# Precompute the Strassen-style weight sums for the down projection during the attention head loop and stage them in DRAM scratch

A Trainium2 kernel in raw Bass, reviewed for correctness before it was run.

## The reference

~~~python
import jax, jax.numpy as jnp
from jax import lax
import numpy as np
D_MODEL = 2048
BATCH = 1
SEQ = 512
DEPTH = 1
CHUNK = 64
N_MIXERS = 2
HEAD_DIM = 128
N_HEADS = D_MODEL // HEAD_DIM
Q_BLOCK = 128
POOL_WINDOWS = (2, 4, 8, 16)
N_POOL_GROUPS = len(POOL_WINDOWS)
POOL_GROUP = D_MODEL // N_POOL_GROUPS
D_FF = -(-8 * D_MODEL // (3 * 256)) * 256
N_FOX_LAYERS = (DEPTH + N_MIXERS - 1) // N_MIXERS
N_POOL_LAYERS = DEPTH // N_MIXERS
RMS_EPS = 1e-6
NEG_INF = -1e30
kernel_name = "fox_pool_hybrid_encoder"
def rmsnorm(x, g):
    xf = x.astype(jnp.float32)
    y = xf * lax.rsqrt(jnp.mean(xf * xf, axis=-1, keepdims=True) + RMS_EPS)
    return (y * g.astype(jnp.float32)).astype(x.dtype)
def forgetting_attention(h, w_in, b_f, g_q, g_k, w_out):
    B, S, D = h.shape
    proj = jnp.einsum('bsd,de->bse', h, w_in)
    q = proj[..., :D].reshape(B, S, N_HEADS, HEAD_DIM)
    k = proj[..., D:2 * D].reshape(B, S, N_HEADS, HEAD_DIM)
    v = proj[..., 2 * D:3 * D].reshape(B, S, N_HEADS, HEAD_DIM)
    f_logit = proj[..., 3 * D:]
    q = rmsnorm(q, g_q)
    k = rmsnorm(k, g_k)
    log_f = jax.nn.log_sigmoid((f_logit + b_f).astype(jnp.float32))
    c = jnp.cumsum(log_f, axis=1).transpose(0, 2, 1)
    nb = S // Q_BLOCK
    q_blocks = q.reshape(B, nb, Q_BLOCK, N_HEADS, HEAD_DIM).transpose(1, 0, 2, 3, 4)
    c_blocks = c.reshape(B, N_HEADS, nb, Q_BLOCK).transpose(2, 0, 1, 3)
    starts = jnp.arange(nb) * Q_BLOCK
    k_pos = jnp.arange(S)
    scale = HEAD_DIM ** -0.5
    def block(args):
        qb, cb, start = args
        s = jnp.einsum('bqhd,bkhd->bhqk', qb, k).astype(jnp.float32) * scale
        s = s + (cb[..., :, None] - c[..., None, :])
        q_pos = start + jnp.arange(Q_BLOCK)
        s = jnp.where(q_pos[:, None] >= k_pos[None, :], s, NEG_INF)
        p = jax.nn.softmax(s, axis=-1).astype(v.dtype)
        return jnp.einsum('bhqk,bkhd->bqhd', p, v)
    o = lax.map(block, (q_blocks, c_blocks, starts))
    o = o.transpose(1, 0, 2, 3, 4).reshape(B, S, D)
    return jnp.einsum('bsd,de->bse', o, w_out)
def multiscale_pool(h, w, b, scale):
    B, S, D = h.shape
    hf = h.astype(jnp.float32)
    cs = jnp.concatenate([jnp.zeros((B, 1, D), jnp.float32), jnp.cumsum(hf, axis=1)], axis=1)
    t = jnp.arange(S)
    means = []
    for g, win in enumerate(POOL_WINDOWS):
        csg = cs[..., g * POOL_GROUP:(g + 1) * POOL_GROUP]
        lo = jnp.maximum(t + 1 - win, 0)
        cnt = (t + 1 - lo).astype(jnp.float32)
        means.append((csg[:, t + 1] - csg[:, lo]) / cnt[None, :, None])
    y = (jnp.concatenate(means, axis=-1) - hf).astype(h.dtype)
    y = jnp.einsum('bsgc,gce->bsge', y.reshape(B, S, N_POOL_GROUPS, POOL_GROUP), w).reshape(B, S, D)
    return (y + b) * scale
def swiglu(h, w_gu, w_down):
    gu = jnp.einsum('bsd,df->bsf', h, w_gu)
    gate, up = gu[..., :D_FF], gu[..., D_FF:]
    return jnp.einsum('bsf,fd->bsd', jax.nn.silu(gate) * up, w_down)
def setup_inputs(seed: int = 0) -> dict:
    key = jax.random.key(seed)
    ks = jax.random.split(key, 13)
    f32 = jnp.float32
    D = D_MODEL
    x = jax.random.normal(ks[0], (BATCH, SEQ, D), f32)
    mix_norm_g = 1.0 + 0.02 * jax.random.normal(ks[1], (DEPTH, D), f32)
    ffn_norm_g = 1.0 + 0.02 * jax.random.normal(ks[2], (DEPTH, D), f32)
    fox_w_in = jax.random.normal(ks[3], (N_FOX_LAYERS, D, 3 * D + N_HEADS), f32) * D ** -0.5
    fox_b_f = 2.0 + 0.5 * jax.random.normal(ks[4], (N_FOX_LAYERS, N_HEADS), f32)
    fox_q_norm_g = 1.0 + 0.02 * jax.random.normal(ks[5], (N_FOX_LAYERS, HEAD_DIM), f32)
    fox_k_norm_g = 1.0 + 0.02 * jax.random.normal(ks[6], (N_FOX_LAYERS, HEAD_DIM), f32)
    fox_w_out = jax.random.normal(ks[7], (N_FOX_LAYERS, D, D), f32) * D ** -0.5
    pool_w = jax.random.normal(ks[8], (N_POOL_LAYERS, N_POOL_GROUPS, POOL_GROUP, POOL_GROUP), f32) * POOL_GROUP ** -0.5
    pool_b = 0.01 * jax.random.normal(ks[9], (N_POOL_LAYERS, D), f32)
    pool_scale = 1.0 + 0.02 * jax.random.normal(ks[10], (N_POOL_LAYERS, D), f32)
    ffn_w_gate_up = jax.random.normal(ks[11], (DEPTH, D, 2 * D_FF), f32) * D ** -0.5
    ffn_w_down = jax.random.normal(ks[12], (DEPTH, D_FF, D), f32) * D_FF ** -0.5
    return {"x": x, "mix_norm_g": mix_norm_g, "ffn_norm_g": ffn_norm_g,
            "fox_w_in": fox_w_in, "fox_b_f": fox_b_f, "fox_q_norm_g": fox_q_norm_g,
            "fox_k_norm_g": fox_k_norm_g, "fox_w_out": fox_w_out,
            "pool_w": pool_w, "pool_b": pool_b, "pool_scale": pool_scale,
            "ffn_w_gate_up": ffn_w_gate_up, "ffn_w_down": ffn_w_down}
def reference(x, mix_norm_g, ffn_norm_g, fox_w_in, fox_b_f, fox_q_norm_g, fox_k_norm_g,
              fox_w_out, pool_w, pool_b, pool_scale, ffn_w_gate_up, ffn_w_down):
    for i in range(DEPTH):
        j = i // N_MIXERS
        h = rmsnorm(x, mix_norm_g[i])
        if i % N_MIXERS == 0:
            x = x + forgetting_attention(h, fox_w_in[j], fox_b_f[j], fox_q_norm_g[j],
                                         fox_k_norm_g[j], fox_w_out[j])
        else:
            x = x + multiscale_pool(h, pool_w[j], pool_b[j], pool_scale[j])
        h = rmsnorm(x, ffn_norm_g[i])
        x = x + swiglu(h, ffn_w_gate_up[i], ffn_w_down[i])
    return x
_drawn_inputs = setup_inputs
def setup_inputs(seed=0):
    import zlib
    import numpy as np
    out = dict(_drawn_inputs(seed))
    spreads = {}
    factors = {'mix_norm_g': 4.2, 'ffn_norm_g': 4.006, 'fox_q_norm_g': 7.391, 'fox_k_norm_g': 8.0}
    for name, (base, spread) in spreads.items():
        noise = np.random.default_rng([zlib.crc32(name.encode()), seed]).standard_normal(out[name].shape)
        drawn = base * np.exp(spread * noise) if base else spread * noise
        out[name] = __import__('jax').numpy.asarray(drawn.astype(out[name].dtype))
    for name, factor in factors.items():
        out[name] = (out[name] * factor).astype(out[name].dtype)
    return out
~~~

## The kernel before

This version passed the check below.

Parts that the change does not touch are left out, as marked.

~~~python
from contextlib import ExitStack
import numpy as np
import concourse.bass as bass
from concourse import mybir
P = 128
F32 = mybir.dt.float32
F32R = mybir.dt.float32r
ALU = mybir.AluOpType
ACT = mybir.ActivationFunctionType
AX = mybir.AxisListType
EPS = 1e-6
NEG_INF = -1e30
BIG = 3.0e38
def encoder_layer(nc, x, mix_g, ffn_g, w_in, b_f, g_q, g_k, w_out, w_gu, w_down, y):
    S, D = x.shape
    NH = b_f.shape[1]
    HD = g_q.shape[1]
    FF = w_down.shape[0]
    NT = S // P
    KU = 4
    KG = D // (KU * P)
    NK = D // P
    CW = 512
    HW = S // 2
    ND = D // CW
    NP = FF // CW
    QKV = 3 * HD
    assert NT == 4 and KG == 4 and ND == 4 and HD == P and S == CW and NH == 16 and FF % CW == 0
    U_OUT = KG * NH
    U_FFN = U_OUT + KG * ND
    B_OUT, B_FFN = 4 * NH, 4 * NH + 4 * ND
    OFF = [0, 128, 384, 768]
    SW = 1280
    NSTEP = FF // (2 * P)
    BLOCKS = [8, 7, 7]
    FIRST = [0, 8, 15]
    R_DOWN = NP
    NR = NP + 2 * len(BLOCKS)
    ROUND_K = [8] * NP + [k for k in BLOCKS for _ in range(2)]
    BASE = [sum(2 * k for k in ROUND_K[:r]) for r in range(NR + 1)]
    UNITS = [(r, g, j) for r in range(NR) for g in range(2) for j in range(ROUND_K[r])]
    NU = len(UNITS)
    LANDED, HI_COUNT, T_COUNT = [], [], []
    in_slot, his, ts = [0] * 4, 0, 0
    for n, (r_, g_, j_) in enumerate(UNITS):
        in_slot[n % 4] += 32
        LANDED.append(in_slot[n % 4])
        T_COUNT.append(ts)
        his += 1 + g_
        ts += g_
        HI_COUNT.append(his)
    A11, A12, S4, S2, S1, S3, A22, A21 = range(8)
    dram_c = nc.dram_tensor("c_scratch", (NH, S), F32, kind="Internal").ap()
    dram_forms = nc.dram_tensor("forms_scratch", (NSTEP, P, 7, HW), F32, kind="Internal").ap()
    dram_x1 = nc.dram_tensor("x1_scratch", (ND, P, NT, CW), F32, kind="Internal").ap()
    ctx = ExitStack()
    with ctx:
        def at(name, offset, shape, dt=F32):
            return nc.alloc_sbuf_tensor_at(name, shape, dt, offset=offset)
        def sem(name):
            return ctx.enter_context(nc.semaphore(name))
        AREA_A = 16512
        AREA_W = AREA_A + 8 * 14336
        AREA_S = AREA_W + 57344
        AREA_C = AREA_S + 32768
# ... lines 66 to 84 left out
        z = at("z", AREA_A + 45056, [P, NT, NH])
        z_abs = at("z_abs", AREA_A + 45312, [P, NT, NH])
        z_log = at("z_log", AREA_A + 45568, [P, NT, NH])
        logf = at("logf", AREA_A + 45824, [P, NT, NH])
        logf_hi = at("logf_hi", AREA_A + 46080, [P, NT, NH], F32R)
        logf_lo = at("logf_lo", AREA_A + 46336, [P, NT, NH], F32R)
        c_rows = at("c_rows", AREA_A + 46592, [NH, S])
        gain_rows = at("gain_rows", AREA_A + 48640, [2 * NK + 2, P])
        act_t = at("act_t", AREA_A + 49152, [P, KG, 2, KU, S], F32R)
        w_raw = at("w_raw", AREA_W, [P, 2, KU, CW])
        w_lo = at("w_lo", AREA_W + 16384, [P, 2, KU, CW], F32R)
        w_hi = at("w_hi", AREA_W + 32768, [P, 2, KU, CW], F32R)
        f_raw = at("f_raw", AREA_W, [P, 4, 4, CW])
        f_lo = at("f_lo", AREA_W, [P, 4, 4, CW], F32R)
        f_hi = at("f_hi", AREA_W + 32768, [P, 3, 4, CW], F32R)
        fa_x = at("fa_x", AREA_W + 32768 + 16384, [P, 8, HW])
        rows = at("rows", AREA_S, [P, ND, NT, CW])
        c_neg = at("c_neg", AREA_S, [P, 2, CW])
        fa_first = at("fa_first", AREA_S, [P, 8, HW])
        fa_a = at("fa_a", AREA_S + 8192, [P, 8, HW])
        c_one = at("c_one", AREA_S + 8192, [P, 2, CW])
        u_two = at("u_two", AREA_S + 12288, [P, 2, CW])
        fa_b = at("fa_b", AREA_S + 24576, [P, 8, HW])
        h_top = at("h_top", AREA_S + 16384, [P, 2, CW])
        h_bot = at("h_bot", AREA_S + 20480, [P, 2, CW])
        place = [AREA_C]
        def small(name, shape, dt=F32):
# ... lines 112 to 143 left out
        G = [ctx.enter_context(nc.psum_tensor(f"gemm{i}", [P, CW], F32)) for i in range(4)]
        X = [ctx.enter_context(nc.psum_tensor(f"aux{i}", [P, CW], F32)) for i in range(4)]
# ... lines 146 to 176 left out
        x1_stored = [sem(f"x1_stored{d}") for d in range(ND)]
        piece_ld, piece_added = sem("piece_loaded"), sem("piece_added")
        early_ld = [sem(f"early_piece_loaded{k}") for k in range(3)]
        last_piece_ld = sem("last_piece_loaded")
        xform_tr, xform_read = sem("xform_tr"), sem("xform_read")
        form_step, form_done = sem("form_step"), sem("form_done")
        aform_hi, aform_lo = sem("aform_hi"), sem("aform_lo")
        rms2_done = sem("rms2_done")
        f_ld = [sem(f"f_loaded{s}") for s in range(4)]
        t_step, f_hi_done, f_lo_done = sem("t_step"), sem("f_hi_done"), sem("f_lo_done")
        unit_done, product_done = sem("unit_done"), sem("product_done")
        p1_read, p2_read, p3_read = sem("p1_read"), sem("p2_read"), sem("p3_read")
        p6_read, p5_read, p7_read, p4_read = (sem("p6_read"), sem("p5_read"),
                                              sem("p7_read"), sem("p4_read"))
        c22_done, c12_done = sem("c22_done"), sem("c12_done")
        silu_top, silu_bot, hidden_done = sem("silu_top"), sem("silu_bot"), sem("hidden_done")
        gate_sum = sem("gate_sum")
        hidden_tr, hidden_read = sem("hidden_tr"), sem("hidden_read")
        forms_stored = [sem("forms_stored0"), sem("forms_stored1")]
# ... lines 196 to 203 left out
        c12_out, c21_out, c22_out = sem("c12_out"), sem("c21_out"), sem("c22_out")
        f32 = lambda ap: ap.bitcast(F32)
        x_cols = x.rearrange("(t p) (d c) -> d p t c", p=P, c=CW)
        y_cols = y.rearrange("(t p) (d c) -> d p t c", p=P, c=CW)
# ... lines 208 to 211 left out
        def fixed(n):
            return isinstance(n, int)
        def wait_product(engine, r, second, nth):
            last = 7 if second else 5
            if nth == last:
                engine.wait_ge(unit_done, BASE[r] + ROUND_K[r] * (2 if second else 1))
            else:
                engine.wait_ge(product_done, 12 * r + (5 if second else 0) + nth + 1)
        PIECES = [((0, 0), (R_DOWN + 1, 0, 2), (R_DOWN + 1, 0, 1)),
                  ((0, 1), (R_DOWN + 1, 0, 3), (R_DOWN + 1, 0, 2)),
# ... lines 222 to 227 left out
        PIECE_ADD, PIECE_LOAD = {}, {}
# ... lines 229 to 236 left out
        LOADS = [LOADS_0, LOADS_1, LOADS_2]
        LOAD_AT, SPLIT_AT, SPLIT_NTH = {}, {}, {}
        for b in range(len(BLOCKS)):
            first = BASE[R_DOWN - 1 + 2 * b]
            for g, j, at, split in LOADS[b]:
                LOAD_AT.setdefault(first + at, []).append((b, g, j))
                SPLIT_AT.setdefault(first + split, []).append((b, g, j))
        for n in sorted(SPLIT_AT):
            for s in SPLIT_AT[n]:
                SPLIT_NTH[s] = len(SPLIT_NTH)
        assert len(SPLIT_NTH) == 2 * NSTEP
        block = ctx.enter_context(nc.Block())
        @block.sync
        def _(sp):
            def load(pair, j, dst, src):
                if not (fixed(pair) and 2 * pair + j < 2):
                    sp.wait_ge(w_lo_done, 2 * (2 * pair + j - 1))
                sp.dma_start(dst, src).then_inc(w_ld[j % 2], 16)
            w_in_v = w_in[:, 0:3 * D].rearrange("(g k p) (s c) -> g p k s c", k=KU, p=P, c=D)
            w_out_v = w_out.rearrange("(g k p) (d c) -> d g p k c", k=KU, p=P, c=CW)
            def load_in(h, kg):
                for s in range(3):
                    load(2 * h, kg, w_raw[:, kg % 2, :, s * HD:(s + 1) * HD],
                         w_in_v[kg, :, :, s, bass.ts(h, HD)])
            def load_c(h):
                if not (fixed(h) and h == 0):
                    sp.wait_ge(bias_done, h)
                sp.dma_start(c_key[:], dram_c[bass.ds(h, 1), :].broadcast_to((P, S)))\
                    .then_inc(ckey_ld, 16)
            for d in range(ND):
# ... lines 267 to 280 left out
            load_c(1)
            with sp.Fori(2, NH) as h:
                load_in(h, 0)
                load_c(h)
# ... lines 285 to 289 left out
            for d in range(ND):
                for kg in range(KG):
                    load(U_OUT // 2, KG * d + kg, w_raw[:, kg % 2], w_out_v[d, kg])
                    if d == 0:
                        sp.wait_ge(oT_lo_done, 2 * kg + 2)
                        sp.dma_start(rows[:, kg], x_cols[kg]).then_inc(x_ld[kg], 16)
                if d > 0:
                    store_x1(d - 1)
            w_gu_v = w_gu.rearrange("(g r i p) (c x) -> g i p r c x", r=2, i=2, p=P, c=2)
            w_down_v = w_down.rearrange("(g r i p) (c x) -> g i p r c x", r=2, i=2, p=P, c=2)
            def load_forms(b, g, j):
                step = FIRST[b] + j
                sp.wait_ge(forms_stored[step % 2], 16 * (step // 2 + 1))
                if g == 0:
                    sp.dma_start(a_raw[j][:, 0:3], dram_forms[step][:, 0:3]).then_inc(first_ld[j], 16)
                else:
                    sp.dma_start(a_raw[j][:, 3:7], dram_forms[step][:, 3:7]).then_inc(second_ld[j], 16)
            for n in range(NU):
                r, g, j = UNITS[n]
                s = n % 4
                if n in (0, 1):
                    sp.wait_ge(w_lo_done, 2 * (U_OUT + 15 + n))
                elif n in (2, 3):
                    sp.wait_ge(slot_done, 4 * (U_OUT + 13 + n))
                else:
                    sp.wait_ge(unit_done, n - 3)
                if r < R_DOWN:
                    src, col = w_gu_v[j // 2, j % 2], r * CW
                else:
                    step = FIRST[(r - R_DOWN) // 2] + j
                    src, col = w_down_v[step // 2, step % 2], (r - R_DOWN) % 2 * CW
                if g == 0:
                    sp.dma_start(f_raw[:, s, 0:2], src[:, :, 0, col:col + CW]).then_inc(f_ld[s], 16)
                    sp.dma_start(f_raw[:, s, 2], src[:, 1, 1, col:col + CW]).then_inc(f_ld[s], 16)
                else:
                    for half in range(2):
                        sp.dma_start(f_raw[:, s, 2 * half:2 * half + 2], src[:, half, :, col:col + CW])\
                            .then_inc(f_ld[s], 16)
                if n == 3:
                    store_x1(ND - 1)
                for which in LOAD_AT.get(n - 4, []):
                    load_forms(*which)
                if n in PIECE_LOAD:
                    k = PIECE_LOAD[n]
                    d, half = PIECES[k][0]
                    src = dram_x1[d][:, 2 * half:2 * half + 2]
                    if k == 0:
                        for m in range(ND):
# ... lines 338 to 340 left out
                    if k < 3:
                        sp.dma_start(early_piece(k), src).then_inc(early_ld[k], 16)
                    elif k < 7:
                        sp.wait_ge(piece_added, k)
                        sp.dma_start(x1_piece[:], src).then_inc(piece_ld, 16)
                    else:
                        sp.wait_ge(x1_p2, 4)
                        sp.dma_start(p2_kept[:], src).then_inc(last_piece_ld, 16)
            sp.wait_ge(x1_p1, NR - 1 - R_DOWN)
            sp.dma_start(y_cols[0][:, 0:2], rows[:, 0, 0:2]).then_inc(y_stored, 16)
# ... lines 351 to 367 left out
            sp.wait_ge(y_stored, 16 * (5 + 6))
        def on_its_own(engine):
            engine.sem_inc(waited, 1)
        @block.gpsimd
# ... lines 372 to 450 left out
        def _(pe):
# ... lines 452 to 510 left out
            ATTN = {0: [("qk", 0), ("qk", 1)], 1: [("qk", 2)], 2: [("qk", 3)], 4: [("scores",)],
                    9: [("prob",)], 11: [("v",)]}
            ATTN_SECOND = {0: [("qk", 0)], 1: [("qk", 1)], 2: [("qk", 2)], 3: [("qk", 3)],
                           5: [("scores",)], 10: [("prob",)], 12: [("v",)]}
            ATTN_LAST = {0: [("qk", 0), ("qk", 1)], 1: [("qk", 2)], 2: [("qk", 3)], 3: [("scores",)],
# ... lines 516 to 560 left out
            def x_split(kg):
                return lambda k: pe.wait_ge(tr_lo, KU * kg + k + 1)
            def in_chunk(h, second=False):
                for kg in range(KG):
                    wait_unit(2 * h, kg)
# ... lines 566 to 696 left out
        def _(act):
            a = nc.scalar
            def split_hi(pair, j, half, in_proj=False, first=False):
                width = QKV if in_proj else CW
                if half == 0:
# ... lines 702 to 710 left out
            for dst, src in ((gain_rows[0:NK, :], mix_g.rearrange("o (k p) -> (o k) p", p=P)),
                             (gain_rows[NK:2 * NK, :], ffn_g.rearrange("o (k p) -> (o k) p", p=P)),
                             (gain_rows[2 * NK:2 * NK + 1, :], g_q),
                             (gain_rows[2 * NK + 1:2 * NK + 2, :], g_k)):
                act.dma_start(dst, src).then_inc(gain_ld, 16)
            act.dma_start(b_f_all[:], b_f.broadcast_to((P, NH))).then_inc(bf_ld, 16)
            def transposed_hi(n, kg, i):
# ... lines 718 to 750 left out
                    a.activation(pT_hi[:, o:o + w], bank[:, 0:w], ACT.Copy).then_inc(pT_hi_done, 1)
            def out_read(h):
                act.wait_ge(o_done, h + 1)
                a.activation(rows_flat[:, bass.ts(h, S)], X[0][:], ACT.Copy).then_inc(o_read, 1)
            def heads_hi(h0, n, u):
                act.wait_ge(slot_done, 4 * (u + 1))
                act.wait_ge(o_read, h0 + n)
                a.activation(act_t[:, h0 // KU, 0, h0 % KU:h0 % KU + n].rearrange("p h c -> p (h c)"),
                             rows_flat[:, h0 * S:(h0 + n) * S], ACT.Copy).then_inc(oT_hi_done, 1)
            def in_chunk(h, second=False, last=False):
                for s in range(16):
                    kg = s // 4
                    if s == 0:
                        evac(h - 1, 3)
                        if second:
                            act.wait_ge(zabs_done, 1)
                            a.activation(z_log[:], z_abs[:], ACT.Exp, scale=-1.0).then_inc(zexp_done, 1)
                            act.wait_ge(zexp_done, 1)
                            a.activation(z_abs[:], z_log[:], ACT.Ln, bias=1.0).then_inc(zlog_done, 1)
                    if s % 2 == 0:
                        split_hi(2 * h, kg + 1, s % 4 // 2, in_proj=not (last and kg == 3))
                    if s == 3:
                        if second:
                            act.wait_ge(c_done, 1)
                            a.activation(c_rows[:], X[2][0:NH, :], ACT.Copy).then_inc(crow_read, 1)
                        qk_split(h - 1)
                    if s == 6:
                        exps(h - 1)
                    if s == (11 if second else 10):
                        prob_split(h - 1)
                    if s == (13 if second else 12):
                        out_read(h - 1)
                    if last and s in (6, 9, 13):
                        g = {6: 0, 9: 1, 13: 2}[s]
                        heads_hi(4 * g, 2, KG * h + g)
                        heads_hi(4 * g + 2, 2, KG * h + g)
                    if s >= 13:
                        evac(h, s - 13)
            act.wait_ge(gain_T, 1)
            a.activation(gain[:], G[0][:, 0:2 * NK + 2], ACT.Copy).then_inc(gain_done, 1)
            act.wait_ge(gain_done, 1)
            a.activation(gain_q[:], gain[:, 2 * NK:2 * NK + 1], ACT.Copy, scale=float(HD) ** -0.5)
            for half in range(2):
                transposed_hi(0, 0, 2 * half)
                transposed_hi(0, 0, 2 * half + 1)
                if half == 0:
                    act.wait_ge(wf_ld, 16)
                split_hi(0, 0, half, in_proj=True, first=True)
            for kg in range(KG):
                for half in range(2):
                    split_hi(0, kg + 1, half, in_proj=True, first=kg < KG - 1)
                if kg < KG - 1:
                    for i in range(KU):
                        transposed_hi(0, kg + 1, i)
                for t in range(NT):
                    x_squares(kg, t)
            act.wait_ge(rms_done, 1)
            for t in range(3):
                evac(0, t)
            in_chunk(1, second=True)
            with act.Fori(2, NH - 1) as h:
                in_chunk(h)
            in_chunk(NH - 1, last=True)
            def form_read(q, fa):
                d, i = q // 2, q % 2
                act.wait_ge(xform_tr, 2 * q + 1)
                if 0 < q < 6:
                    act.wait_ge(aform_lo, q)
                if q >= 6:
                    act.wait_ge(x1_stored[7 - q], 16)
# ... lines 821 to 831 left out
            def weights_hi(n):
                r, g, j = UNITS[n]
                if n < 2:
                    act.wait_ge(slot_done, 4 * (U_OUT + 15 + n))
                elif n == 2:
                    act.wait_ge(aform_lo, 6)
                else:
                    act.wait_ge(unit_done, n - 2)
                if g == 0:
                    act.wait_ge(f_ld[n % 4], LANDED[n])
                    a.activation(f_hi[:, n % 3, 0:3], f_raw[:, n % 4, 0:3], ACT.Copy).then_inc(f_hi_done, 1)
                else:
                    act.wait_ge(t_step, 3 * T_COUNT[n] + 1)
                    a.activation(f_hi[:, n % 3, 0:2], f_raw[:, n % 4, 0:2], ACT.Copy).then_inc(f_hi_done, 1)
            for d in range(ND):
                for s in range(16):
                    if s == 0 and d == 0:
                        evac(NH - 1, 3)
                    if s == 0 and d > 0:
                        x1_squares(d - 1, 3)
                    if s % 2 == 0 and not (d == ND - 1 and s >= 12):
                        split_hi(U_OUT // 2, KG * d + s // 4 + 1, s % 4 // 2)
# ... lines 854 to 868 left out
                            form_read(q, fa_x)
                    for q, at_d, at_s in ((0, 1, 6), (1, 1, 12), (2, 2, 6), (3, 3, 4), (4, 3, 8), (5, 3, 12)):
                        if d == at_d and s == at_s:
                            form_hi(q, fa_x)
                    if d == ND - 1 and s == 13:
                        weights_hi(0)
                    if s >= 13:
                        x1_squares(d, s - 13)
            def weights_hi_rest(n):
                act.wait_ge(t_step, 3 * T_COUNT[n] + 3)
                a.activation(f_hi[:, n % 3, 2:4], f_raw[:, n % 4, 2:4], ACT.Copy).then_inc(f_hi_done, 1)
            def read_p1_p2(r):
                n, b = (r - R_DOWN) % 2, (r - R_DOWN) // 2
                p1 = u_two if r < R_DOWN else junk_act
                if r < R_DOWN:
                    p2 = c_one
                else:
                    p2 = rows[:, n, 0:2] if b == 0 else p2_kept
                if r == 0:
                    act.wait_ge(x1_stored[1], 16)
                    act.wait_ge(aform_lo, 7)
                elif r < R_DOWN:
                    act.wait_ge(forms_stored[0], 16 * r)
                elif r > R_DOWN:
                    act.wait_ge(x1_p1, r - R_DOWN)
                for t in range(2):
                    wait_product(act, r, False, t)
                    a.activation(p1[:, t], bank_a[t][:], ACT.Copy).then_inc(p1_read, 1)
                if r == R_DOWN + 1:
# ... lines 898 to 902 left out
                for t in range(2):
                    wait_product(act, r, False, 2 + t)
                    a.activation(p2[:, t], bank_b[t][:], ACT.Copy).then_inc(p2_read, 1)
            def read_p3(r):
# ... lines 907 to 915 left out
                for t in range(2):
                    wait_product(act, r, False, 4 + t)
                    a.activation(p3[:, t], bank_c[t][:], ACT.Copy).then_inc(p3_read, 1)
            def first_block_read(r):
                n = (r - R_DOWN) % 2
                for t in range(2):
                    wait_product(act, r, True, t)
                    a.activation(rows[:, 2 + n, 2 + t], bank_a[t][:], ACT.Copy).then_inc(p6_read, 1)
                for t in range(2):
                    wait_product(act, r, True, 6 + t)
                    a.activation(rows[:, n, 2 + t], bank_c[t][:], ACT.Copy).then_inc(p4_read, 1)
            def gate_top(r):
# ... lines 928 to 948 left out
            def store_forms(r, i):
                step = 2 * (r - 1) + i
                act.wait_ge(form_done, 8 + step + 1)
                act.dma_start(dram_forms[step], (fa_a, fa_b)[i][:, 0:7]).then_inc(forms_stored[i], 16)
            def down_forms_hi(b, g, j):
                act.wait_ge((second_ld if g else first_ld)[j], 16 * (b + 1))
# ... lines 955 to 958 left out
            for n in range(NU):
# ... lines 960 to 987 left out
                else:
# ... lines 989 to 994 left out
                    if last and r == NR - 1:
                        act.wait_ge(x3_p3, NR - R_DOWN - 2)
                        for t in range(2):
                            wait_product(act, r, True, t)
                            a.activation(p3_kept[:, t], bank_a[t][:], ACT.Copy).then_inc(p6_read, 1)
                for which in SPLIT_AT.get(n + 1, []):
                    down_forms_hi(*which)
        @block.vector
        def _(dve):
            v = nc.vector
            def split_lo(pair, j, half, width=CW, first=False):
                dve.wait_ge(w_hi_done, 2 * (2 * pair + j) + half + 1)
                k = slice(2 * half, 2 * half + 2)
# ... lines 1008 to 1012 left out
                v.tensor_tensor(w_lo[:, j % 2, k, 0:width], w_raw[:, j % 2, k, 0:width],
                                f32(w_hi[:, j % 2, k, 0:width]), ALU.subtract).then_inc(w_lo_done, 1)
            def scaled_lo(out, src, scale, hi):
                return v.scalar_tensor_tensor(out, src, scale, f32(hi), ALU.mult, ALU.subtract)
            def transposed_lo(n, kg, i):
# ... lines 1018 to 1021 left out
            def row_sums(n):
                dve.wait_ge(ssx_done, NT * ND * (n + 1))
                v.tensor_reduce(ss_sum[:], ss_x[:], AX.X, ALU.add).then_inc(sum_done, 1)
            def evac(h, t, first=False):
                dve.wait_ge(evac_act, NT * h + t + 1)
                if first:
# ... lines 1028 to 1051 left out
            def biased_scores(h):
# ... lines 1053 to 1055 left out
                for i in range(NT):
                    if i != 1:
                        dve.wait_ge(score_done, 3 * h + max(i, 1))
                        on_its_own(dve)
                    c = slice(OFF[i], OFF[i] + P * (i + 1))
                    v.tensor_tensor_reduce(out=prob[:, c], in0=src[i], in1=bias_t[:, c], scale=-1.0,
                                           scalar=BIG, op0=ALU.add, op1=ALU.min,
                                           accum_out=neg_max[:, i:i + 1]).then_inc(max_done, 1)
# ... lines 1064 to 1085 left out
                dve.wait_ge(z_done, NT)
                v.scalar_tensor_tensor(z_abs[:], z[:], -1.0, z[:], ALU.mult, ALU.max).then_inc(zabs_done, 1)
                dve.wait_ge(zlog_done, 1)
                v.scalar_tensor_tensor(logf[:], z[:], 0.0, z_abs[:], ALU.min, ALU.subtract)\
                    .then_inc(logf_done, 1)
                dve.wait_ge(logf_done, 1)
                v.tensor_copy(logf_hi[:], logf[:]).then_inc(logf_hi_done, 1)
                dve.wait_ge(logf_hi_done, 1)
                v.tensor_tensor(logf_lo[:], logf[:], f32(logf_hi[:]), ALU.subtract).then_inc(logf_split, 1)
            def in_chunk(h, second=False, last=False):
                for s in range(16):
                    kg = s // 4
                    if s == 0:
                        normalise_qk(h - 1, 2)
                        evac(h - 1, 3, first=second)
                        if second:
                            log_forget()
                    if s % 2 == 0:
                        split_lo(2 * h, kg + 1, s % 4 // 2, CW if last and kg == 3 else QKV)
                    if s == 0:
                        normalise_qk(h - 1, 3)
                    if s == 3:
                        if second:
                            dve.wait_ge(c_done, 2)
                            v.tensor_copy(c_cols[:].rearrange("p t h -> p (t h)"), X[3][:, 0:NT * NH])\
                                .then_inc(ccol_read, 1)
                        qk_split(h - 1)
                    if s == (7 if second else 5):
                        biased_scores(h - 1)
                    if s == 8:
                        normalise_prob(h - 1)
                    if s == (11 if second else 10):
                        prob_split(h - 1)
                    if last and s in (6, 9, 13):
# ... lines 1120 to 1128 left out
            for half in range(2):
                transposed_lo(0, 0, 2 * half)
                transposed_lo(0, 0, 2 * half + 1)
                split_lo(0, 0, half, QKV, first=True)
            for kg in range(KG):
                for half in range(2):
                    split_lo(0, kg + 1, half, QKV, first=kg < KG - 1)
                if kg < KG - 1:
                    for i in range(KU):
                        transposed_lo(0, kg + 1, i)
            row_sums(0)
            for t in range(3):
                evac(0, t, first=True)
                if t > 0:
                    normalise_qk(0, t - 1)
            in_chunk(1, second=True)
            with dve.Fori(2, NH - 1) as h:
                in_chunk(h)
            in_chunk(NH - 1, last=True)
            def block_sums(nth, fa):
                v.tensor_tensor(fa[:, S1], fa[:, A21], fa[:, A22], ALU.subtract).then_inc(form_step, 1)
                v.tensor_tensor(fa[:, S3], fa[:, A11], fa[:, A21], ALU.subtract).then_inc(form_step, 1)
                dve.wait_ge(form_step, 3 * nth + 1)
                v.tensor_tensor(fa[:, S2], fa[:, S1], fa[:, A11], ALU.subtract).then_inc(form_step, 1)
                dve.wait_ge(form_step, 3 * nth + 3)
                v.tensor_tensor(fa[:, S4], fa[:, A12], fa[:, S2], ALU.add).then_inc(form_done, 1)
# ... lines 1155 to 1166 left out
            def weights_lo(n):
                g = UNITS[n][1]
                dve.wait_ge(f_hi_done, HI_COUNT[n])
                v.tensor_tensor(f_lo[:, n % 4, 0:3 + g], f_raw[:, n % 4, 0:3 + g],
                                f32(f_hi[:, n % 3, 0:3 + g]), ALU.subtract).then_inc(f_lo_done, 1)
            for d in range(ND):
# ... lines 1173 to 1208 left out
            def sums_t1_t3(n):
                dve.wait_ge(f_ld[n % 4], LANDED[n])
                f = f_raw[:, n % 4]
                v.tensor_tensor(f[:, 0:2], f[:, 0:2], f[:, 1:4:2], ALU.add).then_inc(t_step, 1)
            def sums_t2_t4(n):
                f = f_raw[:, n % 4]
                dve.wait_ge(t_step, 3 * T_COUNT[n] + 1)
                v.tensor_tensor(f[:, 3], f[:, 0], f[:, 3], ALU.add).then_inc(t_step, 1)
                dve.wait_ge(t_step, 3 * T_COUNT[n] + 2)
                v.tensor_tensor(f[:, 2], f[:, 3], f[:, 2], ALU.add).then_inc(t_step, 1)
            def weights_lo_halves(n):
                for half in range(2):
# ... lines 1221 to 1229 left out
            def second_pass_read(r):
                if r == 0:
                    dve.wait_ge(x1_stored[2], 16)
                for t in range(2):
                    wait_product(dve, r, True, t)
                    v.tensor_tensor(u_two[:, t], bank_a[t][:], u_two[:, t], ALU.add).then_inc(p6_read, 1)
                for t in range(2):
                    dve.wait_ge(p6_read, 2 * r + t + 1)
                    wait_product(dve, r, True, 2 + t)
                    v.tensor_tensor(h_bot[:, t], bank_d[t][:], u_two[:, t], ALU.subtract).then_inc(p5_read, 1)
                for t in range(2):
                    dve.wait_ge(p5_read, 2 * r + t + 1)
                    wait_product(dve, r, True, 4 + t)
                    v.tensor_tensor(c_neg[:, t], bank_b[t][:], h_bot[:, t], ALU.subtract).then_inc(c22_done, 1)
                    v.tensor_tensor(u_two[:, t], bank_b[t][:], u_two[:, t], ALU.add).then_inc(p7_read, 1)
                for t in range(2):
                    dve.wait_ge(p7_read, 2 * r + t + 1)
                    wait_product(dve, r, True, 6 + t)
                    v.tensor_tensor(u_two[:, t], bank_c[t][:], u_two[:, t], ALU.add).then_inc(p4_read, 1)
            def up_top(r):
# ... lines 1250 to 1265 left out
            def hidden_sums(r, i):
                step = 2 * (r - 1) + i
                dve.wait_ge(hidden_read, 2 * step + 2)
                block_sums(8 + step, (fa_a, fa_b)[i])
            def down_forms_lo(b, g, j):
# ... lines 1271 to 1311 left out
            def last_products(r):
# ... lines 1313 to 1316 left out
                for t in range(2):
                    wait_product(dve, r, True, 2 + t)
                    v.tensor_tensor(p3_kept[:, t], bank_d[t][:], p3_kept[:, t], ALU.subtract).then_inc(p5_p6, 1)
                for t in range(2):
# ... lines 1321 to 1324 left out
                for t in range(2):
                    dve.wait_ge(x4_p5, t + 1)
                    wait_product(dve, r, True, 4 + t)
                    x2, x4 = rows[:, 1, 2 + t], rows[:, 3, 2 + t]
                    v.tensor_tensor(x4, x4, bank_b[t][:], ALU.subtract).then_inc(c22_out, 1)
                    dve.wait_ge(x2_p6, t + 1)
                    v.tensor_tensor(x2, bank_b[t][:], x2, ALU.add).then_inc(x2_p7, 1)
                for t in range(2):
                    dve.wait_ge(x2_p7, t + 1)
                    wait_product(dve, r, True, 6 + t)
                    x2 = rows[:, 1, 2 + t]
                    v.tensor_tensor(x2, bank_c[t][:], x2, ALU.add).then_inc(c21_out, 1)
# ... lines 1337 to 1347 left out
            def add_p6(r):
                n = (r - R_DOWN) % 2
                for t in range(2):
                    wait_product(dve, r, True, t)
                    x4 = rows[:, 2 + n, 2 + t]
                    v.tensor_tensor(x4, bank_a[t][:], x4, ALU.subtract).then_inc(p6_read, 1)
            def add_p7(r):
# ... lines 1355 to 1357 left out
                for t in range(2):
                    dve.wait_ge(p6_read, 2 * r + t + 1)
                    wait_product(dve, r, True, 4 + t)
                    x4, x3 = rows[:, 2 + n, 2 + t], rows[:, 2 + n, t]
                    v.tensor_tensor(x4, bank_b[t][:], x4, ALU.add).then_inc(x4_p7, 1)
                    v.tensor_tensor(x3, bank_b[t][:], x3, ALU.add).then_inc(p7_read, 1)
            def add_p4(r):
                n = (r - R_DOWN) % 2
                for t in range(2):
                    wait_product(dve, r, True, 6 + t)
                    x2 = rows[:, n, 2 + t]
                    v.tensor_tensor(x2, bank_c[t][:], x2, ALU.add).then_inc(p4_read, 1)
            def add_p5(r):
                n = (r - R_DOWN) % 2
                for t in range(2):
                    dve.wait_ge(p4_read, 2 * r + t + 1)
                    wait_product(dve, r, True, 2 + t)
                    x2 = rows[:, n, 2 + t]
                    v.tensor_tensor(x2, bank_d[t][:], x2, ALU.add).then_inc(x2_p5, 1)
# ... lines 1377 to 1393 left out
                for t in range(2):
                    dve.wait_ge(x2_p5, 2 * (r - R_DOWN) + t + 1)
                    x2, x4 = rows[:, n, 2 + t], rows[:, 2 + n, 2 + t]
                    v.tensor_tensor(x2, x2, x4, ALU.subtract).then_inc(x2_x4, 1)
            x1_add(ND - 1, 3)
            for n in range(NU):
                r, g, j = UNITS[n]
                hidden = 1 <= r <= R_DOWN
                last = j == ROUND_K[r] - 1
                sums = n + 2 < NU and UNITS[n + 2][1] == 1
                lo_first = (g == 0 and j >= ROUND_K[r] - 2) or (g == 1 and j == 0)
                if sums and not lo_first:
                    sums_t1_t3(n + 2)
                if n + 1 < NU:
                    if lo_first and UNITS[n + 1][1] == 1:
                        weights_lo_halves(n + 1)
                    else:
                        weights_lo(n + 1)
                if sums and lo_first:
                    sums_t1_t3(n + 2)
                if sums:
                    sums_t2_t4(n + 2)
                if g == 0:
# ... lines 1417 to 1480 left out
_INS = ["x", "mix_norm_g", "ffn_norm_g", "fox_w_in", "fox_b_f", "fox_q_norm_g", "fox_k_norm_g",
        "fox_w_out", "ffn_w_gate_up", "ffn_w_down"]
def kernel(**inputs):
# ... lines 1484 to 1487 left out
    for name in _INS:
# ... lines 1489 to 1492 left out
        aps[name] = nc.dram_tensor(f"in_{name}", a.shape, mybir.dt.from_np(a.dtype),
                                   kind="ExternalInput").ap()
    shape = arrays["in_x"].shape
    y = nc.dram_tensor("out_y", shape, F32, kind="ExternalOutput").ap()
# ... lines 1497 to 1500 left out
~~~

## The change

The down-projection rounds need four combined weight blocks per unit, and the Vector engine used to form them in place just before each second-pass unit. This version moves that work into attention chunks 2 to 12, where ScalarE loads the raw `w_down` blocks, VectorE makes the sums and ScalarE stores them to `dram_t`. Two 8 KiB staging buffers, `pre_w` and `pre_rows`, use SBUF that is idle at that stage. The second-pass down units then load finished sums, so their high/low split waits on the load instead of on the sums.

~~~diff
--- before.py
+++ after.py
@@ -51,8 +51,10 @@
         HI_COUNT.append(his)
     A11, A12, S4, S2, S1, S3, A22, A21 = range(8)
     dram_c = nc.dram_tensor("c_scratch", (NH, S), F32, kind="Internal").ap()
     dram_forms = nc.dram_tensor("forms_scratch", (NSTEP, P, 7, HW), F32, kind="Internal").ap()
+    PRE_FIRST, PRE_END = 2, 2 + FF // CW
+    dram_t = nc.dram_tensor("t_scratch", (PRE_END, 2, 2, P, 4, CW), F32, kind="Internal").ap()
     dram_x1 = nc.dram_tensor("x1_scratch", (ND, P, NT, CW), F32, kind="Internal").ap()
     ctx = ExitStack()
     with ctx:
         def at(name, offset, shape, dt=F32):
@@ -90,8 +92,9 @@
         logf_lo = at("logf_lo", AREA_A + 46336, [P, NT, NH], F32R)
         c_rows = at("c_rows", AREA_A + 46592, [NH, S])
         gain_rows = at("gain_rows", AREA_A + 48640, [2 * NK + 2, P])
         act_t = at("act_t", AREA_A + 49152, [P, KG, 2, KU, S], F32R)
+        pre = [at("pre_w", AREA_W + 49152, [P, 4, CW]), at("pre_rows", AREA_S + 24576, [P, 4, CW])]
         w_raw = at("w_raw", AREA_W, [P, 2, KU, CW])
         w_lo = at("w_lo", AREA_W + 16384, [P, 2, KU, CW], F32R)
         w_hi = at("w_hi", AREA_W + 32768, [P, 2, KU, CW], F32R)
         f_raw = at("f_raw", AREA_W, [P, 4, 4, CW])
@@ -182,8 +185,10 @@
         form_step, form_done = sem("form_step"), sem("form_done")
         aform_hi, aform_lo = sem("aform_hi"), sem("aform_lo")
         rms2_done = sem("rms2_done")
         f_ld = [sem(f"f_loaded{s}") for s in range(4)]
+        pre_ld, pre_stored = [sem("pre_loaded0"), sem("pre_loaded1")], [sem("pre_stored0"), sem("pre_stored1")]
+        pre_step = sem("pre_step")
         t_step, f_hi_done, f_lo_done = sem("t_step"), sem("f_hi_done"), sem("f_lo_done")
         unit_done, product_done = sem("unit_done"), sem("product_done")
         p1_read, p2_read, p3_read = sem("p1_read"), sem("p2_read"), sem("p3_read")
         p6_read, p5_read, p7_read, p4_read = (sem("p6_read"), sem("p5_read"),
@@ -244,8 +249,9 @@
         for n in sorted(SPLIT_AT):
             for s in SPLIT_AT[n]:
                 SPLIT_NTH[s] = len(SPLIT_NTH)
         assert len(SPLIT_NTH) == 2 * NSTEP
+        w_down_v = w_down.rearrange("(g r i p) (c x) -> g i p r c x", r=2, i=2, p=P, c=2)
         block = ctx.enter_context(nc.Block())
         @block.sync
         def _(sp):
             def load(pair, j, dst, src):
@@ -295,9 +301,8 @@
                         sp.dma_start(rows[:, kg], x_cols[kg]).then_inc(x_ld[kg], 16)
                 if d > 0:
                     store_x1(d - 1)
             w_gu_v = w_gu.rearrange("(g r i p) (c x) -> g i p r c x", r=2, i=2, p=P, c=2)
-            w_down_v = w_down.rearrange("(g r i p) (c x) -> g i p r c x", r=2, i=2, p=P, c=2)
             def load_forms(b, g, j):
                 step = FIRST[b] + j
                 sp.wait_ge(forms_stored[step % 2], 16 * (step // 2 + 1))
                 if g == 0:
@@ -320,11 +325,19 @@
                     src, col = w_down_v[step // 2, step % 2], (r - R_DOWN) % 2 * CW
                 if g == 0:
                     sp.dma_start(f_raw[:, s, 0:2], src[:, :, 0, col:col + CW]).then_inc(f_ld[s], 16)
                     sp.dma_start(f_raw[:, s, 2], src[:, 1, 1, col:col + CW]).then_inc(f_ld[s], 16)
-                else:
+                elif r < R_DOWN:
                     for half in range(2):
                         sp.dma_start(f_raw[:, s, 2 * half:2 * half + 2], src[:, half, :, col:col + CW])\
+                            .then_inc(f_ld[s], 16)
+                else:
+                    if r == R_DOWN and j == 0:
+                        for b in range(2):
+                            sp.wait_ge(pre_stored[b], 16 + 16 * NSTEP)
+                    made = dram_t[PRE_FIRST + step // 2, step % 2, (r - R_DOWN) % 2]
+                    for half in range(2):
+                        sp.dma_start(f_raw[:, s, 2 * half:2 * half + 2], made[:, 2 * half:2 * half + 2])\
                             .then_inc(f_ld[s], 16)
                 if n == 3:
                     store_x1(ND - 1)
                 for which in LOAD_AT.get(n - 4, []):
@@ -756,9 +769,19 @@
                 act.wait_ge(slot_done, 4 * (u + 1))
                 act.wait_ge(o_read, h0 + n)
                 a.activation(act_t[:, h0 // KU, 0, h0 % KU:h0 % KU + n].rearrange("p h c -> p (h c)"),
                              rows_flat[:, h0 * S:(h0 + n) * S], ACT.Copy).then_inc(oT_hi_done, 1)
-            def in_chunk(h, second=False, last=False):
+            def load_blocks(h, u):
+                act.wait_ge(pre_stored[u % 2], 32 * (h - PRE_FIRST) + 16 * (u // 2) + 16)
+                src = w_down_v[bass.ds(h - PRE_FIRST, 1), u // 2].rearrange("o p r c x -> (o p) r c x")
+                for r in range(2):
+                    act.dma_start(pre[u % 2][:, 2 * r:2 * r + 2], src[:, r, :, u % 2 * CW:(u % 2 + 1) * CW])\
+                        .then_inc(pre_ld[u % 2], 16)
+            def store_sums(h, u):
+                act.wait_ge(pre_step, 12 * (h - PRE_FIRST) + 3 * u + 3)
+                dst = dram_t[bass.ds(h, 1), u // 2, u % 2].rearrange("o p f x -> (o p) f x")
+                act.dma_start(dst, pre[u % 2][:]).then_inc(pre_stored[u % 2], 16)
+            def in_chunk(h, second=False, last=False, sums=False):
                 for s in range(16):
                     kg = s // 4
                     if s == 0:
                         evac(h - 1, 3)
@@ -768,8 +791,10 @@
                             act.wait_ge(zexp_done, 1)
                             a.activation(z_abs[:], z_log[:], ACT.Ln, bias=1.0).then_inc(zlog_done, 1)
                     if s % 2 == 0:
                         split_hi(2 * h, kg + 1, s % 4 // 2, in_proj=not (last and kg == 3))
+                    if sums and s in (0, 1, 8):
+                        load_blocks(h, {0: 0, 1: 1, 8: 2}[s])
                     if s == 3:
                         if second:
                             act.wait_ge(c_done, 1)
                             a.activation(c_rows[:], X[2][0:NH, :], ACT.Copy).then_inc(crow_read, 1)
@@ -777,10 +802,14 @@
                     if s == 6:
                         exps(h - 1)
                     if s == (11 if second else 10):
                         prob_split(h - 1)
+                    if sums and s == 10:
+                        load_blocks(h, 3)
                     if s == (13 if second else 12):
                         out_read(h - 1)
+                    if sums and s in (5, 8, 13, 14):
+                        store_sums(h, {5: 0, 8: 1, 13: 2, 14: 3}[s])
                     if last and s in (6, 9, 13):
                         g = {6: 0, 9: 1, 13: 2}[s]
                         heads_hi(4 * g, 2, KG * h + g)
                         heads_hi(4 * g + 2, 2, KG * h + g)
@@ -807,9 +836,13 @@
             act.wait_ge(rms_done, 1)
             for t in range(3):
                 evac(0, t)
             in_chunk(1, second=True)
-            with act.Fori(2, NH - 1) as h:
+            for b in range(2):
+                act.sem_inc(pre_stored[b], 16)
+            with act.Fori(PRE_FIRST, PRE_END) as h:
+                in_chunk(h, sums=True)
+            with act.Fori(PRE_END, NH - 1) as h:
                 in_chunk(h)
             in_chunk(NH - 1, last=True)
             def form_read(q, fa):
                 d, i = q // 2, q % 2
@@ -840,9 +873,12 @@
                 if g == 0:
                     act.wait_ge(f_ld[n % 4], LANDED[n])
                     a.activation(f_hi[:, n % 3, 0:3], f_raw[:, n % 4, 0:3], ACT.Copy).then_inc(f_hi_done, 1)
                 else:
-                    act.wait_ge(t_step, 3 * T_COUNT[n] + 1)
+                    if r < R_DOWN:
+                        act.wait_ge(t_step, 3 * T_COUNT[n] + 1)
+                    else:
+                        act.wait_ge(f_ld[n % 4], LANDED[n])
                     a.activation(f_hi[:, n % 3, 0:2], f_raw[:, n % 4, 0:2], ACT.Copy).then_inc(f_hi_done, 1)
             for d in range(ND):
                 for s in range(16):
                     if s == 0 and d == 0:
@@ -874,9 +910,10 @@
                         weights_hi(0)
                     if s >= 13:
                         x1_squares(d, s - 13)
             def weights_hi_rest(n):
-                act.wait_ge(t_step, 3 * T_COUNT[n] + 3)
+                if UNITS[n][0] < R_DOWN:
+                    act.wait_ge(t_step, 3 * T_COUNT[n] + 3)
                 a.activation(f_hi[:, n % 3, 2:4], f_raw[:, n % 4, 2:4], ACT.Copy).then_inc(f_hi_done, 1)
             def read_p1_p2(r):
                 n, b = (r - R_DOWN) % 2, (r - R_DOWN) // 2
                 p1 = u_two if r < R_DOWN else junk_act
@@ -1091,9 +1128,20 @@
                 dve.wait_ge(logf_done, 1)
                 v.tensor_copy(logf_hi[:], logf[:]).then_inc(logf_hi_done, 1)
                 dve.wait_ge(logf_hi_done, 1)
                 v.tensor_tensor(logf_lo[:], logf[:], f32(logf_hi[:]), ALU.subtract).then_inc(logf_split, 1)
-            def in_chunk(h, second=False, last=False):
+            def pre_sums(h, u):
+                f = pre[u % 2]
+                dve.wait_ge(pre_ld[u % 2], 64 * (h - PRE_FIRST) + 32 * (u // 2) + 32)
+                on_its_own(dve)
+                v.tensor_tensor(f[:, 0:2], f[:, 0:2], f[:, 1:4:2], ALU.add).then_inc(pre_step, 1)
+                dve.wait_ge(pre_step, 12 * (h - PRE_FIRST) + 3 * u + 1)
+                on_its_own(dve)
+                v.tensor_tensor(f[:, 3], f[:, 0], f[:, 3], ALU.add).then_inc(pre_step, 1)
+                dve.wait_ge(pre_step, 12 * (h - PRE_FIRST) + 3 * u + 2)
+                on_its_own(dve)
+                v.tensor_tensor(f[:, 2], f[:, 3], f[:, 2], ALU.add).then_inc(pre_step, 1)
+            def in_chunk(h, second=False, last=False, sums=False):
                 for s in range(16):
                     kg = s // 4
                     if s == 0:
                         normalise_qk(h - 1, 2)
@@ -1103,8 +1151,10 @@
                     if s % 2 == 0:
                         split_lo(2 * h, kg + 1, s % 4 // 2, CW if last and kg == 3 else QKV)
                     if s == 0:
                         normalise_qk(h - 1, 3)
+                    if sums and s in (4, 7, 11, 12):
+                        pre_sums(h, {4: 0, 7: 1, 11: 2, 12: 3}[s])
                     if s == 3:
                         if second:
                             dve.wait_ge(c_done, 2)
                             v.tensor_copy(c_cols[:].rearrange("p t h -> p (t h)"), X[3][:, 0:NT * NH])\
@@ -1141,9 +1191,11 @@
                 evac(0, t, first=True)
                 if t > 0:
                     normalise_qk(0, t - 1)
             in_chunk(1, second=True)
-            with dve.Fori(2, NH - 1) as h:
+            with dve.Fori(PRE_FIRST, PRE_END) as h:
+                in_chunk(h, sums=True)
+            with dve.Fori(PRE_END, NH - 1) as h:
                 in_chunk(h)
             in_chunk(NH - 1, last=True)
             def block_sums(nth, fa):
                 v.tensor_tensor(fa[:, S1], fa[:, A21], fa[:, A22], ALU.subtract).then_inc(form_step, 1)
@@ -1399,9 +1451,9 @@
             for n in range(NU):
                 r, g, j = UNITS[n]
                 hidden = 1 <= r <= R_DOWN
                 last = j == ROUND_K[r] - 1
-                sums = n + 2 < NU and UNITS[n + 2][1] == 1
+                sums = n + 2 < NU and UNITS[n + 2][1] == 1 and UNITS[n + 2][0] < R_DOWN
                 lo_first = (g == 0 and j >= ROUND_K[r] - 2) or (g == 1 and j == 0)
                 if sums and not lo_first:
                     sums_t1_t3(n + 2)
                 if n + 1 < NU:
~~~

## The check

The check is the build for the chip, then a run in the instruction-level simulator with its race detector on. The run must end, and the outputs must be finite and agree with the reference within bounds. The ways it can end:

A. it passes
B. a data race: two accesses to the same memory (SBUF, PSUM or DRAM) that nothing orders, a PSUM bank conflict among them
C. a semaphore race: a wait that different increments can meet, or an increment or clear that is not ordered with a wait and can change what the wait sees
D. deadlock or hang: instructions wait on each other for ever, whether the build finds the cycle, the simulator stops, or the run times out
E. NaN or inf turns up in an output or on the way
F. wrong values: finite, but they differ from the reference by more than the check allows
G. a read of memory that was never written or still holds another tile's data, or an access out of bounds
H. the build refuses the kernel: no space, an operand or instruction that the hardware rules do not allow, or a check of the builder such as low-precision accumulation
I. the chip stops the program with an error

## The review, before the run

**Sizes.** FF = 5632, so NP = 11, NSTEP = 22 and PRE_END = 13. The loop with sums runs h = 2..12, which is 11 trips of four units. Unit u of trip h covers step 2(h-2) + u//2 and column half u%2. The reader takes `dram_t[PRE_FIRST + step // 2, step % 2, (r - R_DOWN) % 2]`, which is the same cell. The load fills slots 2r + c, as the old `f_raw` load did, and the three additions are unchanged. Layout and numerics are safe.

**Counts inside the loop.**
- `pre_ld[b]` gains 32 per unit and 64 per trip. The wait `64 * (h - PRE_FIRST) + 32 * (u // 2) + 32` needs both DMAs of the current unit.
- `pre_step` gains 12 per trip, and the waits at 3u+1, 3u+2 and 3u+3 match.
- `pre_stored[b]` starts at 16 and gains 32 per trip. Each reload of a buffer waits for the previous store from it. The final value is 16 + 32·11 = 368, which equals SP's `16 + 16 * NSTEP`.
- The `pre_step` increments all come from VectorE in order, and each later load or store of a buffer depends on the wait before it, so no wait can be met by a different one.

**Deadlock.** ACT's stores at s = 5, 8, 13, 14 need DVE sums at s = 4, 7, 11, 12. Those need ACT loads at s = 0, 1, 8, 10. DVE's other work before each point needs only earlier ACT, PE, GpSimd and SP steps. No cycle is visible.

**Down rounds.** `T_COUNT` is waited on only for r < R_DOWN, and all units counted before such a unit really make sums. In later rounds `weights_hi` waits on `f_ld`. `weights_hi_rest` follows it on ACT, and DVE's split is ordered through `f_hi_done`. SP waits for both `pre_stored` totals before its first read of `dram_t`.

**First use of the buffers.** `pre_rows` covers `rows[:, 3]`, which earlier appears to hold x. ACT has waited on the transposes, and `rms_done` follows all the squares, so the first load is ordered. `pre_w` starts where `w_hi` ends (32768 + 16384 = 49152).

**Last use of the buffers: least trust.** `pre_rows` is at AREA_S + 24576 and is 8192 bytes long. Attention output goes to `rows_flat[:, bass.ts(h, S)]`, 2048 bytes per head. SP's wait on `oT_lo_done` before it loads `rows[:, kg]` indicates that this is the same memory as `rows`. Head 12 therefore starts at 12·2048 = 24576, the first byte of `pre_rows`.

The last store from `pre_rows` is u = 3, h = 12, issued by ACT at s = 14 of chunk 12. It takes `pre_stored[1]` from 352 to 368. The last ACT wait on that semaphore is in `load_blocks(12, 3)`, for 32·10 + 16 + 16 = 352, which is the store of u = 1.

Chunk 13 runs without `sums`, so it has no `pre_stored` wait. At s = 12 it calls `out_read(12)`, which waits only on `o_done` and overwrites the region that the store reads. The only wait for 368 is SP's, many phases later, and nothing brings it back to ACT before this write.

Issuing both from ACT does not order them. The Trainium skill's DMA page says the completion semaphore is the ordering an author has. A full chunk of elapsed time probably hides the overlap, but it is not a dependency.

`pre_w` has the same gap. Its last store (u = 2, h = 12) raises `pre_stored[0]` to 368, and no engine but SP waits for it. `fa_x` lies at the same address, AREA_W + 49152, and `form_read(q, fa_x)` writes it in the output projection; `f_hi` slot 2 reuses it too. The diff adds no wait there. Older stores are guarded, for example by `act.wait_ge(forms_stored[0], 16 * r)`. ACT waits for 368 on both semaphores after the sums loop would close both gaps.

**Smaller doubts.** ACT pre-seeds `pre_stored` with 16, while the same DMA page asks for a semaphore at zero on its first DMA use. The register-offset `rearrange` over a unit dimension should build.

Chances: A 11%, B 75%, C 3%, D 2%, E 0%, F 1%, G 2%, H 5%, I 1%.
Forecast: B.

## The result

The version failed with a data race.

~~~text
RaceCondition: Single-core race (core 0)
WRITE(rows_87) without proper synchronization with prior op READ(pre_rows_79) that updates pre_stored1 to 368, but this WRITE only waited on pre_stored1 >= 352. The prior op is SDMA packets on HWDGE queue of Activation (qActDynamicHW) engines 0,1,2,3,4,5,6,7,8,9,10,11,12,13,14,15 (#136 on engine 0).
Prior Instruction I-10020 : ACT DMACopy out=[dt.float32@t_scratch_set:R[Activation_tmp_10018][[2048, 128], [1, 2048]], R64[Activation_bcreg1_lo:Activation_bcreg1_hi]] in=[dt.float32@pre_rows_79_set:[[2048, 128], [1, 2048]], R64[Activation_bcreg1_lo:Activation_bcreg1_hi]] queue=qActDynamicHW mode=Copy oob_is_err=True cce_op=AluOpType.bypass single_packet=False ant_dge_precooked=True  update:S[pre_stored1]+=16
Current Instruction I-10134 : ACT Activation out=[dt.float32@rows_87_set:R[Activation_tmp_10132][[8192, 128], [1, 512]]] in=[dt.float32@aux0_set:[[512, 128], [1, 512]], 0, 1, 0] func=ActivationFunctionType.Copy  update:S[o_read]++1
~~~

## The repair

A later version passed the same check. Against the failing version:

~~~diff
--- before.py
+++ after.py
@@ -800,18 +800,20 @@
                             a.activation(c_rows[:], X[2][0:NH, :], ACT.Copy).then_inc(crow_read, 1)
                         qk_split(h - 1)
                     if s == 6:
                         exps(h - 1)
                     if s == (11 if second else 10):
                         prob_split(h - 1)
                     if sums and s == 10:
                         load_blocks(h, 3)
                     if s == (13 if second else 12):
+                        if not (second or sums):
+                            act.wait_ge(pre_stored[1], 16 + 16 * NSTEP)
                         out_read(h - 1)
                     if sums and s in (5, 8, 13, 14):
                         store_sums(h, {5: 0, 8: 1, 13: 2, 14: 3}[s])
                     if last and s in (6, 9, 13):
                         g = {6: 0, 9: 1, 13: 2}[s]
                         heads_hi(4 * g, 2, KG * h + g)
                         heads_hi(4 * g + 2, 2, KG * h + g)
                     if s >= 13:
                         evac(h, s - 13)
@@ -1332,18 +1334,20 @@
             def add_p3(r):
                 n = (r - R_DOWN) % 2
                 dve.wait_ge(p3_read, 2 * r + 2)
                 x3 = rows[:, 2 + n, 0:2]
                 v.tensor_tensor(x3, x3, p3_kept[:], ALU.add).then_inc(x3_p3, 1)
             def add_p1(r):
                 n = (r - R_DOWN) % 2
                 dve.wait_ge(p1_read, 2 * r + 2)
                 dve.wait_ge(p2_read, 2 * r + 2)
+                if r >= R_DOWN + 2:
+                    dve.wait_ge(x1_p2, r - R_DOWN - 1)
                 x1 = rows[:, n, 0:2]
                 v.tensor_tensor(x1, x1, junk_act[:], ALU.add).then_inc(x1_p1, 1)
             def take_p1(r):
                 n = (r - R_DOWN) % 2
                 dve.wait_ge(p5_read, 2 * r + 2)
                 x4 = rows[:, 2 + n, 2:4]
                 v.tensor_tensor(x4, x4, junk_act[:], ALU.subtract).then_inc(x4_p1, 1)
             def take_last_p1(r):
                 x4 = rows[:, 3, 2:4]
~~~

## Which parts matter

Each of these was run through the same check:

- only the part of the repair at lines 809 to 809 (from `out_read(h - 1)`) of the failing version: failed with a data race ("RaceCondition: Single-core race (core 0) / READ(rows_87) without proper synchronization with prior op WRITE(rows_87) which is DVE instruction #2086, but this READ is only synchronized with DVE instructions through #2085. / Prior Instruction I-14892 : DVE TensorTensor wait:S[p2_read]>=34 out=[dt.float32@rows_87_set+2048:[[8192, 128], [1, 1024]]] in=[dt.float32@rows_87_set+2048:[[8192, 128], [1, 1024]], dt.float32@p2_kept_50_set:[[1024, 128], [1, 1024]]] op=AluOpType.add  update:S[x1_p2]++1")
- only the part of the repair at lines 1341 to 1341 (from `x1 = rows[:, n, 0:2]`) of the failing version: failed with a data race, as before

## Why

**The fault.** `pre_rows` sits at `AREA_S + 24576` and is 8192 bytes long, inside `rows`, which starts at `AREA_S`. `out_read` writes head h at `rows_flat[:, bass.ts(h, S)]`, 2048 bytes per head, so heads 12 to 14 land on `pre_rows`.

**The arithmetic.**
- `pre_stored[1]` starts at 16 and gains 32 per trip over the 11 trips h = 2 to 12, ending at 368.
- The store that takes it to 368 is u = 3 of trip 12, issued at s = 14. This is the `READ(pre_rows_79)` in the message.
- ACT's last wait on that semaphore is in `load_blocks(12, 3)`: 32·10 + 16 + 16 = 352. This is the `pre_stored1 >= 352` in the message.
- In trip 12, `out_read(11)` ends at byte 24576, just short of the buffer. In chunk 13, `out_read(12)` begins on its first byte and waits only on `o_done`.
- Both instructions are issued by ACT, but the store is an asynchronous DMA. Issue order does not make ACT's later write wait for the DMA's read.

**The first repair.** `act.wait_ge(pre_stored[1], 16 + 16 * NSTEP)` is a wait for 368. The guard `not (second or sums)` places it in chunks 13, 14 and 15. The wait in chunk 13 does the work, and in 14 and 15 it is already met. It adds the missing dependency, so it cures the race.

**A second race.** With only that line the check fails again, at a DVE write to `rows` that a later read is not ordered after. The printed write waits for `p2_read` 34, which is 2·16 + 2, so it belongs to the last round, r = 16. Offset 2048 is `rows[:, 1, 0:2]`, with n = (16 − 11) % 2 = 1. The partial message does not print the reader, but the repair puts its wait right before `add_p1` reads that slice.

`add_p1` waits on `p1_read` and `p2_read`, which ACT raises. Neither shows that DVE's own addition of `p2_kept` has finished. The repair waits for `x1_p2` to reach r − 12, which gives 1 to 4 for r = 13 to 16 and agrees with `sp.wait_ge(x1_p2, 4)`. This too is a real dependency.

The version before the change passed without this wait. The likely reason is that `sums` in the down rounds made DVE wait on its own `t_step`, and made ACT wait on `t_step` before the `f_hi_done` that DVE waits for. Either can cover earlier DVE work. The change removed both for r >= R_DOWN. The call sites of `add_p1` and of the other addition are left out, so this stays an inference.

**What the runs decide.** Each part alone fails with a data race, and both together pass, so both are needed.

**`pre_w`.** The repair adds no wait on `pre_stored[0]`, and the check passes. A likely reason is that the last `pre_w` store is issued before the last `pre_rows` store on the same queue. Both have 128 partitions, and the message lists engines 0 to 15 for the later one. The Trainium skill's page "DMA: Bandwidth & Descriptors" says that within one queue of one engine, a later descriptor's completion means the earlier one has finished reading. Whether the checker relies on that is not shown.

## On a chip

The first race is a real hazard in principle: a late store would send attention output into `dram_t[12, 1, 1]` and spoil the down projection, though nearly a whole chunk of work separates the two, so it would probably show seldom or never; this rests on the code, and no chip run is shown. Whether the second would bite is open: the Trainium skill's page "VectorE: DVE Perf Modes" reports that on trn2, without a semaphore, a read of the tail of a tile that the previous DVE op just wrote came back stale, and that one intervening DVE op removed it. How much other DVE work lies between that write and that read is left out above.

## The review in hindsight

The forecast was right, and the deciding step was the address of head 12: "12·2048 = 24576, the first byte of `pre_rows`", set against a last ACT wait of 352 where the final store reaches 368. The tool printed both numbers.

Two points remain. The review said "`pre_w` has the same gap", which holds for the failing version, where ACT waits for neither final value, and asked for waits on both semaphores. The repaired version passes with a wait on `pre_stored[1]` alone, and the review had not considered that the later store on the same queue can bound the earlier one's reads.

It also closed the down rounds by checking that the `T_COUNT` values still match. It did not ask what else the removed `t_step` waits might have ordered on DVE. The body of `add_p1` and the call sites were left out, so the second race could not be located by reading. The removal itself was visible in the `sums` line and in `weights_hi`, and deserved a doubt.

## What to carry to other kernels

When a staging buffer borrows space inside another tensor, find the first later write to each of its bytes and check that the writing engine has waited for the final value of the last DMA's semaphore, or for something else that shows that DMA's access to be finished. Waits inside a loop commonly lag by one use, so check that a wait after the loop covers the last store, even when the same engine issues both the store and the overwrite. When a change deletes work together with its waits, check which other accesses may have been ordered by them. After one race is fixed, run the check again, since here a second race appeared only after the first was gone.
